# A change to a kernel

A Trainium2 kernel in raw Bass. Each change is traced through the code before it is run; then its result is given, and at the end why.

## The inputs

From the reference program:

~~~python
D_MODEL = 1024
BATCH = 1
SEQ = 256
DEPTH = 2
CHUNK = 64
N_MIXERS = 4
N_A = len(range(0, DEPTH, N_MIXERS))
N_B = len(range(1, DEPTH, N_MIXERS))
N_C = len(range(2, DEPTH, N_MIXERS))
N_D = len(range(3, DEPTH, N_MIXERS))
EPS = 1e-6
Q_BLOCK = 128
MLA_HEADS = 16
MLA_NOPE = 64
MLA_ROPE = 32
MLA_QK = MLA_NOPE + MLA_ROPE
MLA_V = 64
MLA_Q_RANK = 384
MLA_KV_RANK = 256
ROPE_BASE = 10000.0
ML_HEADS = 4
ML_QK = D_MODEL // 8
ML_V = D_MODEL // 4
GATE_CAP = 15.0
GLA_HEADS = 4
GLA_K = D_MODEL // 8
GLA_V = D_MODEL // 4
GLA_GATE_RANK = 16
GLA_TAU = 16.0
CONV_WIDTH = 31
D_FF = 4 * D_MODEL
N_A_LAYERS = DEPTH // 2
N_B_LAYERS = DEPTH - N_A_LAYERS
D_FF_2 = 2816
CONV_WIDTH_2 = 3
N_HEADS = 16
N_KV_GROUPS = 4
HEADS_PER_GROUP = N_HEADS // N_KV_GROUPS
HEAD_DIM = D_MODEL // N_HEADS
N_BRANCH = 3
CMP_BLOCK = 32
CMP_STRIDE = 16
CMP_HIDDEN = 2 * HEAD_DIM
SLC_BLOCK = 64
N_SELECT = 16
WINDOW = 512
N_BUCKETS = 32
MAX_EXACT = N_BUCKETS // 2
MAX_DISTANCE = 4096
NEG = -1e30
def setup_inputs(seed=0):
    out = dict(first_inputs(seed))
    for name, value in second_inputs(seed + 1).items():
        if name != "x":
            out[name + "_2"] = value
    return out
def setup_inputs(seed=0):
    import zlib
    import numpy as np
    out = dict(_drawn_inputs(seed))
    spreads = {}
    factors = {'norm_mix': 2.83,
     'mla_q_norm': 8.0,
     'mla_kv_norm': 8.0,
     'mla_q_gain': 8.0,
     'mla_k_gain': 8.0,
     'mlstm_head_norm': 6.938,
     'ffn1_norm_2': 8.0,
     'mix_norm_2': 3.63,
     'ffn2_norm_2': 21.486,
     'attn_q_norm_2': 27.336,
     'kv_norm_2': 26.603,
     'k_norm_2': 23.448,
     'cmp_pe_k_2': 106.845,
     'cmp_pe_v_2': 199.555,
     'rel_bias_2': 29.062}
    for name, (base, spread) in spreads.items():
        noise = np.random.default_rng([zlib.crc32(name.encode()), seed]).standard_normal(out[name].shape)
        drawn = base * np.exp(spread * noise) if base else spread * noise
        out[name] = __import__('jax').numpy.asarray(drawn.astype(out[name].dtype))
    for name, factor in factors.items():
        out[name] = (out[name] * factor).astype(out[name].dtype)
    return out
~~~

## The kernel

This version passes the check below. Parts that the changes do not touch are left out, as marked.

~~~python
from contextlib import ExitStack
import numpy as np
import concourse.bass as bass
from concourse import mybir
F32 = mybir.dt.float32
F32R = mybir.dt.float32r
ACT = mybir.ActivationFunctionType
ALU = mybir.AluOpType
AX_X = mybir.AxisListType.X
P = 128
S = 256
TB = S // P
# ... lines 13 to 21 left out
H, NOPE, ROPE, VD = 16, 64, 32, 64
QK = NOPE + ROPE
HALF = ROPE // 2
KQ, KKV = Q_RANK // P, KV_RANK // P
# ... lines 26 to 31 left out
G, HG, DH = 4, 4, 64
NC, CSTRIDE, CBLOCK = 15, 16, 32
# ... lines 34 to 66 left out
def constants():
# ... lines 68 to 71 left out
    put("blockdiag", np.kron(np.eye(2), np.ones((DH, DH))))
    put("causal", np.triu(np.ones((P, P))))
    put("select", np.kron(np.eye(MH), np.ones((1, P))))
# ... lines 75 to 82 left out
    hot[bucket, np.arange(2 * S)] = rel >= 0
    hot[BUCKETS] = np.where(rel < 0, NEG, 0.0)
    put("onehot", hot)
    freq = np.float32(10000.0) ** (-np.arange(HALF, dtype=np.float32) / np.float32(HALF))
    ang = (np.arange(S, dtype=np.float32)[:, None] * freq[None, :]).astype(np.float32)
    for name, f in (("cos", np.concatenate([np.cos(ang)] * 2, axis=1)), ("sin", np.concatenate([-np.sin(ang), np.sin(ang)], axis=1))):
        put(name, f.reshape(TB, P, ROPE).transpose(1, 0, 2).reshape(P, TB * ROPE))
    put("valid", (np.arange(S) >= CBLOCK - 1).astype(np.float32).reshape(TB, P).T)
    put("groups", np.kron(np.eye(G), np.ones((NC, 1))))
    at = CONST["onehot"]
    for tb in range(TB):
        c[QK + tb, at + tb * P:at + tb * P + 64] = 1.0
        c[QK + tb, at + S + tb * P + 64:at + S + (tb + 1) * P] = NEG
    return c
def build(nc, x_in, tiles, vecs, rows, consts, rel_bias, w1c_k, w1c_v, w2c_k, w2c_v, y_out):
    ctx = ExitStack()
    with ctx:
        def sb(name, shape, dt=F32):
            return ctx.enter_context(nc.sbuf_tensor(name, shape, dt))
        def sem(name):
            return ctx.enter_context(nc.semaphore(name))
        raw = [sb(f"raw{s}", [P, TILE]) for s in range(RING)]
        w_hi = [sb(f"w_hi{s}", [P, TILE], F32R) for s in range(RING)]
        w_lo = [sb(f"w_lo{s}", [P, TILE], F32R) for s in range(RING)]
        x = sb("x", [P, KD * S])
        scratch = sb("scratch", [P, 12 * S])
        half, fsum, sq = ([scratch[:, (4 * j + s) * S:(4 * j + s + 1) * S] for s in range(4)] for j in range(3))
        sil = [sb(f"sil{s}", [P, S]) for s in range(2)]
        vec = sb("vec", [P, N_VEC])
        row = sb("row", [P, N_ROW])
        con = sb("con", [P, N_CONST])
        ones = sb("ones", [P, P])
        eps = sb("eps", [P, 1])
        std = sb("std", [P, 64])
        rstd = sb("rstd", [P, 64])
        ssq = sb("ssq", [P, S])
        stdb = sb("stdb", [P, S])
        rb = sb("rb", [P, S])
        rs = sb("rs", [P, S])
        relb = sb("relb", [BUCKETS + 1, H])
        bias_row = sb("bias_row", [H, 2 * S])
        kT = sb("kT", [P, 4 * S])
        vtok = sb("vtok", [P, TB * 2 * G * (DH + 1) + P - DH - 1])
        kcT = sb("kcT", [P, G * NC])
        vc = sb("vc", [P, G * DH])
        sb("apart", [P, 120])
        with nc.sbuf_tensor("os", [P, KD * 2 * S], F32R) as os_:
            pass
        bias = sb("bias", [P, H * S])
        with nc.sbuf_tensor("w1c_all", [P, 2 * 16 * P], F32) as w1c_all:
            pass
        xs = sb("xs", [P, KD * 2 * S], F32R)
        sb("apart_h", [P, 128])
        with nc.sbuf_tensor("hs", [P, FF1 * 2 * S], F32R) as hs:
            pass
        arena = sb("arena", [P, FF1 * 2 * S])
        def part(at, n):
            return arena[:, at:at + n]
        psum = ctx.enter_context(nc.psum_tensor("psum", [P, 8 * BANK], F32))
        def bank(b, a=0, z=BANK, p=slice(None)):
            return psum[p, b * BANK + a:b * BANK + z]
        def const(name, a, z, p=slice(None)):
            at = CONST[name]
            return con[p, at + a:at + z]
        ident = const("ident", 0, P)
        STAT, RB = 4, 5
        tile_loaded = [sem(f"tile_loaded{s}") for s in range(RING)]
        hi_ready, lo_ready = sem("hi_ready"), sem("lo_ready")
        tile_done = sem("tile_done")
        out_read = sem("out_read")
        half_ready = sem("half_ready")
        vec_loaded, loaded = sem("vec_loaded"), sem("loaded")
        x_loaded = [sem(f"x_loaded{j}") for j in range(4)]
        n_gates = sem("n_gates")
        const_ready = sem("const_ready")
        ssq_ready = sem("ssq_ready")
        stat_done, std_ready = sem("stat_done"), sem("std_ready")
        sq_ready = sem("sq_ready")
        xhi_ready, xs_ready = sem("xhi_ready"), sem("xs_ready")
        hhi_ready, hs_ready = sem("hhi_ready"), sem("hs_ready")
# ... lines 163 to 168 stand in the diff
        head_sq, head_sum, head_std = sem("head_sq"), sem("head_sum"), sem("head_std")
        head_k, a_mask, a_rows, a_rope = sem("head_k"), sem("a_mask"), sem("a_rows"), sem("a_rope")
        cq_added = sem("cq_added")
        a_keys, pool_step = sem("a_keys"), sem("pool_step")
        a_st, a_turn, a_qkT, a_s, a_max, a_exp = (sem(f"a_{n}") for n in ("st", "turn", "qkT", "s", "max", "exp"))
        a_pT, a_pTs, a_pv, a_o = (sem(f"a_{n}") for n in ("pT", "pTs", "pv", "o"))
        o_turn = {n: sem(f"turn_{n}") for n in ("o_a", "o_m", "o_n")}
        m_gates, m_tanh, m_rows, m_at, m_cols, m_floor, m_bcd, m_st, m_logw, m_exp, m_ptd = (
            sem(f"m_{n}") for n in ("gates", "tanh", "rows", "at", "cols", "floor", "bcd", "st", "logw", "exp", "ptd"))
        m_one_, m_num, m_hd, m_sqd, m_stdd, m_gated = (sem(f"m_{n}") for n in ("one", "num", "hd", "sqd", "stdd", "gated"))
        c_loaded, c_loaded2, c_sqd, c_sum, c_std, c_bias, c_gelu, c_kc, c_kcsqd, c_kcss, c_kcstdd = (
            sem(f"c_{n}") for n in ("loaded", "loaded2", "sqd", "sum", "std", "bias", "gelu", "kc", "kcsqd", "kcss", "kcstdd"))
        c_flat_, c_swap, c_swapped = (sem(f"c_{n}") for n in ("flat", "swap", "swapped"))
        c_kn, c_kt, c_kT, c_hd, c_vcd, c_end = (sem(f"c_{n}") for n in ("kn", "kt", "kT", "hd", "vcd", "end"))
        n_gturn, n_sqd, n_sum, n_std_, n_root, n_scaled, n_turn, n_qTd, n_cs, n_clog, n_cexp, n_cTs, n_co = (
            sem(f"n_{n}") for n in ("gturn", "sqd", "sum", "std", "root", "scaled", "turn", "qTd", "cs", "clog", "cexp", "cTs", "co"))
        n_s, n_log, n_exp, n_pT, n_pTd, n_pv, n_od, n_added, n_oo = (
            sem(f"n_{n}") for n in ("s", "log", "exp", "pT", "pTd", "pv", "od", "added", "oo"))
        half0, hid0, sil0, n_half, n_hid, n_sil = {}, {}, {}, 0, 0, 0
        SCALED = ["down_0", "down_1", "out_0", "out_1", "out_2", "out_3"]
        for name, _, outs in STAGES:
            half0[name], hid0[name], sil0[name] = n_half, n_hid, n_sil
            kind = name.split("_")[0]
            if kind == "up":
                n_half += outs
            n_hid += {"up": outs, "glu": outs // 2, "cin": outs // 3}.get(kind, 0)
            n_sil += {"glu": outs // 2}.get(kind, 0)
        RES = [n for n, _, _ in STAGES if n.split("_")[0] in ("wo", "down", "out", "cout")]
        POOL_TILES = [(TILE0["uq"] + 2, TILE0["wo_a"] + RING), (TILE0["mv"] + RING, TILE0["wo_m"] + RING), (TILE0["nq"] + RING, TILE0["wo_n"] + RING)]
        DVE_TILES = [(0, POOL_TILES[0][0]), (POOL_TILES[0][1], POOL_TILES[1][0]), (POOL_TILES[1][1], POOL_TILES[2][0]), (POOL_TILES[2][1], N_TILES)]
        class Steps:
            def __init__(self):
                self.base, self.n = 0, 0
            def mark(self, ins):
                ins.then_inc(dve_step, 1)
                self.n += 1
                return self.base + self.n
        def at(t, start, n):
            return t[:, start:start + n] if isinstance(start, int) else t[:, bass.ds(start, n)]
        cqf = part(0, (KQ + KKV) * S)
        q_tok = part(2048, TB * H * QK)
        k_tok = part(2048 + 3072, TB * H * NOPE)
        v_tok = part(2048 + 5120, TB * H * (VD + 1))
        v3 = v_tok.rearrange("p (n c) -> p n c", c=VD + 1)
        o_tok = part(0, TB * H * VD)
        kr_tok = part(9248, TB * ROPE)
        ss = part(9312, 4 * H + 2)
        rope_t = [part(9408 + P * j, P) for j in range(2)]
        mscr = [part(9664 + 1024 * j, 1024) for j in range(3)]
        HEAD_SQ = [(k_tok[:, tb * 1024:(tb + 1) * 1024], NOPE, 2 * H + tb * H) for tb in range(TB)] + [(kr_tok, ROPE, 4 * H)]
        HEAD_SQ += [(q_tok[:, tb * 1536 + j * 768:tb * 1536 + (j + 1) * 768], QK, tb * H + j * 8) for j in range(2) for tb in range(TB)]
        prob = [part(9664 + 384 * j, 384) for j in range(2)]
        probT = [part(9664 + 768 + 384 * j, 384) for j in range(2)]
        q_st = [part(12736 + 768 * j, TB * 2 * QK) for j in range(2)]
        k_st = [part(12736 + 768 * j + 384, TB * 2 * QK) for j in range(2)]
        qkT = [part(14272 + 512 * j, 512) for j in range(2)]
        mx, nmx, rinv = ([part(15296 + 8 * j + 2 * u, TB) for u in range(4)] for j in range(3))
        turn_bank, score_bank = ([(OUT0["uv"] + j + k) % 4 for k in range(2)] for j in (0, 2))
        gq, gk = row[:, ROW["q_gain"]:ROW["q_gain"] + QK], row[:, ROW["k_gain"]:ROW["k_gain"] + QK]
        kr3 = kr_tok.rearrange("p (t h d) -> p t h d", t=TB, h=1)
        cos, sin = (con[:, CONST[n]:CONST[n] + TB * ROPE].rearrange("p (t d) -> p t d", t=TB) for n in ("cos", "sin"))
        def rotate(engine, then, v, heads):
            a, b = (t[:, 0:TB * heads * ROPE].rearrange("p (t h d) -> p t h d", t=TB, h=heads) for t in rope_t)
            c4, s4 = (t.unsqueeze(2).to_broadcast([P, TB, heads, ROPE]) for t in (cos, sin))
            engine.tensor_tensor(a, v, c4, ALU.mult)
            engine.tensor_tensor(b[:, :, :, 0:HALF], v[:, :, :, HALF:], s4[:, :, :, 0:HALF], ALU.mult)
            then(engine.tensor_tensor(b[:, :, :, HALF:], v[:, :, :, 0:HALF], s4[:, :, :, HALF:], ALU.mult))
            return engine.tensor_tensor(v, a, b, ALU.add)
        ASQ = part(2048, KD * S)
        def ahead(step, i, u, n):
            if not (isinstance(i, int) and 4 * i + u + n >= H):
                step(i + 1 if u + n >= 4 else i, (u + n) % 4)
        def heads_loop(engine, *steps_):
            def four(i):
                for u in range(4):
                    for step in steps_:
                        step(i, u)
            four(0)
            with engine.Fori(1, H // 4 - 1) as i:
                four(i)
# ... lines 249 to 257 left out
        m_row = [arena[0:MH, 6208 + j * S:6208 + (j + 1) * S] for j in range(8)]
# ... lines 259 to 333 left out
        def _(sp):
# ... lines 335 to 358 left out
        def _(pool):
            pool.memset(ones[:, :], 1.0).then_inc(const_ready, 1)
# ... lines 361 to 367 left out
            def stage(h, first):
                def cols(t, size):
# ... lines 370 to 374 left out
                then.n = first
                qs, ks = (t[h // 2 % 2].rearrange("p (t h d) -> p t h d", t=TB, h=2) for t in (q_st, k_st))
                rk = cols(rstd[:, 2 * H:4 * H], 1)
                gains = gq.unsqueeze(1).unsqueeze(1).to_broadcast([P, TB, 2, QK])
                pool.tensor_tensor(ks[:, :, :, 0:NOPE], cols(k_tok, NOPE), rk.to_broadcast([P, TB, 2, NOPE]), ALU.mult)
                pool.tensor_tensor(ks[:, :, :, NOPE:QK], kr3.to_broadcast([P, TB, 2, ROPE]), rk.to_broadcast([P, TB, 2, ROPE]), ALU.mult)
                then(pool.tensor_tensor(qs, cols(q_tok, QK), gains, ALU.mult))
                rotate(pool, then, qs[:, :, :, NOPE:QK], 2).then_inc(a_st, 1)
            pool.wait_ge(loaded, 16 * 3)
            for j in range(2):
                pool.tensor_copy(qkT[j][QK:QK + TB, :], const("onehot", 0, 2 * S, slice(QK, QK + TB))).then_inc(a_rows, 1)
# ... lines 386 to 423 left out
        def _(act):
# ... lines 425 to 442 left out
            def used(name, tiles_, first=0):
                for t in range(TILE0[name] + first, TILE0[name] + tiles_):
# ... lines 445 to 478 left out
            def up(name):
                t0, o0 = TILE0[name], OUT0[name]
                with act.Fori(0, FF1 // 4) as i:
                    for u in range(4):
# ... lines 483 to 488 left out
                        act.activation(at(hs, i * (8 * S) + u * 2 * S, S), fsum[b][:, :], ACT.Copy).then_inc(hhi_ready, 1)
            def glu(name, between=None):
                t0, o0 = TILE0[name], OUT0[name]
                between = between or {}
                def four(i):
                    for u in range(4):
# ... lines 495 to 498 left out
                        else:
                            act.activation(at(hs, i * (4 * S) + (u // 2) * 2 * S, S), fsum[(o0 + u) % 4][:, :],
# ... lines 501 to 509 left out
            def conv():
                name = "cin"
                t0, o0 = TILE0[name], OUT0[name]
                with act.Fori(0, KD // 4) as i:
                    for u in range(12):
                        split(t0 + u + RING, i * 3)
                        if u % 3 == 2:
                            m = u // 3
                            act.wait_ge(out_read, i * 12 + (o0 + u + 1))
                            act.activation(at(hs, i * (8 * S) + m * 2 * S, S), conv_y[m % 2], ACT.Copy).then_inc(hhi_ready, 1)
            def mla():
# ... lines 521 to 558 left out
                def turned(i, u):
                    act.wait_ge(a_turn, i * 4 + (u + 1))
                    act.activation(qkT[u % 2][0:QK, :], bank(turn_bank[u % 2], 0, 512, slice(0, QK)), ACT.Copy).then_inc(a_qkT, 1)
# ... lines 562 to 589 left out
            def mlstm():
# ... lines 591 to 599 left out
                act.activation(m_tf, m_nb, ACT.Ln, bias=ones[0:MH, 0:1]).then_inc(m_tanh, 1)
# ... lines 601 to 652 left out
            def other_rows(o):
                act.wait_ge(c_swap, o + 1)
                blk, g = c_blk[o // 2], 2 * (o % 2)
                act.activation(blk[0:DH, :, g + 1], by_step(bank(6 + o % 2, 0, S, slice(0, DH)), 0), ACT.Copy)
                act.activation(blk[DH:P, :, g], by_step(bank(6 + o % 2, 0, S, slice(DH, P)), 1), ACT.Copy).then_inc(c_swapped, 1)
# ... lines 658 to 811 left out
        def _(dve):
# ... lines 813 to 817 left out
            def take_lo(t, q=0):
# ... lines 819 to 821 left out
                if isinstance(q, int) and t + RING * q in (first for first, _ in DVE_TILES if first):
# ... lines 823 to 847 left out
            def plain(name, outs, dst, p=slice(None), lo=False, between=None):
# ... lines 849 to 856 left out
            def narrow(name, width, out_bank=None):
                b = OUT0[name] % 4
                dve.wait_ge(tile_done, TILE0[name] + 1)
                dve.tensor_copy(fsum[b][0:width, :], bank(out_bank or b, 0, S, slice(0, width))).then_inc(out_read, 1)
# ... lines 861 to 922 left out
            def h_lo(name, src, chunk, count):
                dve.wait_ge(hhi_ready, count)
                dve.tensor_tensor(at(hs, chunk + S, S), src, hi_of(at(hs, chunk, S)), ALU.subtract).then_inc(hs_ready, 1)
# ... lines 926 to 998 left out
            def mla():
# ... lines 1000 to 1008 left out
                first, second = (ASQ[:, 0:2 * KQ * S].rearrange("p (k s) -> p k s", s=KQ * S)[:, :, n * S:(n + 1) * S] for n in range(2))
                then(dve.tensor_tensor(first, first, second, ALU.add))
# ... lines 1011 to 1015 left out
                def head_sums(n):
                    src, d, first = HEAD_SQ[n]
                    w = src.shape[-1]
                    dve.wait_ge(head_sq, n + 1)
                    dve.tensor_reduce(ss[:, first:first + w // d], mscr[n % 3][:, 0:w].rearrange("p (n d) -> p n d", d=d), AX_X, ALU.add)\
# ... lines 1021 to 1043 left out
                dve.tensor_scalar(bias_row[:, :], bank(6, 0, 2 * S, slice(0, H)), -1.0, None, ALU.mult).then_inc(bias_done, 1)
# ... lines 1045 to 1079 left out
                def outputs(i, u):
# ... lines 1081 to 1083 left out
                    first = i * (4 * VD) + u * VD
                    o = o3[:, :, first:first + VD] if isinstance(i, int) else o3[:, :, bass.ds(first, VD)]
# ... lines 1086 to 1101 left out
            def mlstm():
# ... lines 1103 to 1105 left out
                for o, (dst, b) in enumerate(((m_ti, "b_i"), (m_tf, "b_f"))):
                    k = OUT0["mgate"] + o
                    dve.wait_ge(tile_done, TILE0["mgate"] + o + 1)
                    dve.tensor_tensor(dst, bank(k % 4, 0, S, slice(0, MH)), rb[0:MH, :], ALU.mult).then_inc(out_read, 1)
# ... lines 1110 to 1187 left out
            def nsa_kv():
# ... lines 1189 to 1206 left out
                for o in range(4):
# ... lines 1208 to 1212 left out
                    for e, own in enumerate((g, g + 1)):
                        rows = slice(e * DH, (e + 1) * DH)
# ... lines 1215 to 1237 left out
            def compressed():
# ... lines 1239 to 1244 left out
                for e in range(2):
                    rows = slice(e * DH, (e + 1) * DH)
# ... lines 1247 to 1252 left out
                dve.tensor_tensor(vc[0:n, :].rearrange("p (g d) -> p g d", g=G),
                                  bank(7, 0, DH, slice(0, n)).unsqueeze(1).to_broadcast([n, G, DH]),
                                  const("groups", 0, G, slice(0, n)).unsqueeze(2).to_broadcast([n, G, DH]), ALU.mult).then_inc(c_end, 1)
            def nsa():
# ... lines 1257 to 1281 left out
                def compressed_logits(g):
                    views = [(cl3[tb][:, 8 * g:8 * g + 8, 0:c], c, first) for tb, (c, first) in enumerate(((NC0, 9), (NC, 1)))]
                    for tb, (cl, c, first) in enumerate(views):
                        raw_ = bank(n_bank[tb], SIDE, BANK).rearrange("p (j x) -> p j x", j=4)[:, :, 0:2 * NC]
                        ins = dve.tensor_tensor(cl.rearrange("p (j e) c -> p j e c", e=2),
                                                raw_.rearrange("p j (e c) -> p j e c", e=2)[:, :, :, 0:c],
                                                b4[:, 8 * g:8 * g + 8, first:first + c, CSTRIDE - 1].rearrange("p (j e) c -> p j e c", e=2),
                                                ALU.add)
                    then(ins)
                    for tb, (cl, c, _) in enumerate(views):
                        ins = dve.tensor_reduce(cmx3[:, tb, 8 * g:8 * g + 8], cl, AX_X, ALU.min)
                    then(ins)
                    for tb, (cl, c, _) in enumerate(views):
# ... lines 1295 to 1299 left out
                def compressed_scales(g):
                    dve.wait_ge(n_cexp, 2 * g + 2)
                    mine = slice(8 * g, 8 * g + 8)
                    for tb, c in enumerate((NC0, NC)):
                        ins = dve.tensor_reduce(crs3[:, tb, mine], cl3[tb][:, mine, 0:c], AX_X, ALU.add)
                    then(ins)
                    then(dve.reciprocal(crs3[:, :, mine], crs3[:, :, mine]))
                    then(dve.tensor_tensor(csc3[:, :, mine], crs3[:, :, mine], gate4[:, :, mine, 0], ALU.mult))
                    valid = const("valid", 0, TB).unsqueeze(2).to_broadcast([P, TB, 8])
                    then(dve.tensor_tensor(csc3[:, :, mine], csc3[:, :, mine], valid, ALU.mult))
                def compressed_outputs(g, tb):
                    if g:
                        dve.wait_ge(n_oo, 4)
                    src = psum[:, 0:4 * BANK].rearrange("p (b c) -> p b c", b=4)[:, :, SIDE:].rearrange("p b (e d) -> p b e d", e=2)
                    dve.tensor_tensor(n_oc[:, tb * 512:(tb + 1) * 512].rearrange("p (b e d) -> p b e d", b=4, e=2), src,
                                      csc3[:, tb, 8 * g:8 * g + 8].rearrange("p (b e) -> p b e", b=4).unsqueeze(3).to_broadcast([P, 4, 2, DH]),
                                      ALU.mult).then_inc(n_co, 1)
                def logits(k, e):
                    h = 2 * k + e
                    dve.wait_ge(n_s, h + 1)
                    if k >= 2:
                        dve.wait_ge(n_exp, h - 3)
                    for tb, (a, z) in enumerate([(0, P), (P, 3 * P)]):
                        table = bias[:, h * S + (P if tb == 0 else 0):(h + 1) * S]
                        for br in range(2):
                            m = 2 * tb + br
                            ins = dve.tensor_tensor_reduce(out=n_l[h % 4][:, br * 384 + a:br * 384 + z], in0=bank(n_bank[2 * e + br], a, z), in1=table,
                                                           scale=1.0, scalar=3.0e38, op0=ALU.add, op1=ALU.min,
                                                           accum_out=n_mn[h % 4][:, m:m + 1])
                    ins.then_inc(n_log, 1)
                def outputs(k, e):
                    h = 2 * k + e
                    dve.wait_ge(n_pv, h + 1)
                    pv = bank(6 + e).rearrange("p (n c) -> p n c", c=P)
                    ri, sc = n_ri[h % 4], n_sc[h % 4]
                    then(dve.reciprocal(ri.unsqueeze(2), pv[:, :, DH:DH + 1]))
                    then(dve.tensor_tensor(sc.rearrange("p (t b) -> p t b", b=2), ri.rearrange("p (t b) -> p t b", b=2),
                                           gate4[:, :, h, 1:3], ALU.mult))
                    if h >= 4:
                        dve.wait_ge(n_added, h - 3)
                    dve.tensor_tensor(n_br[h % 4].rearrange("p (n d) -> p n d", d=DH), pv[:, :, 0:DH],
                                      sc.unsqueeze(2).to_broadcast([P, 4, DH]), ALU.mult).then_inc(n_od, 1)
                dve.tensor_scalar(n_nr, rstd[:, 0:TB], -1.0, None, ALU.mult).then_inc(n_root, 1)
                then(dve.tensor_scalar(n_nr8, rstd[:, 0:TB], -DH ** -0.5, None, ALU.mult))
                dve.memset(n_cl[0], 0.0)
                dve.memset(n_cpT, 0.0)
                evacuate(0)
                query_sums(0)
                query_scales(0)
                dve.wait_ge(bias_in, 16 * (P // COPIES))
                evacuate(1)
                logits(0, 0)
                query_sums(1)
                narrow("ngate", 3 * H, 6)
                dve.wait_ge(n_cs, TB)
                compressed_logits(0)
                logits(0, 1)
                query_scales(1)
                for k in range(PAIRS):
                    if k + 1 < PAIRS:
                        logits(k + 1, 0)
                        dve.wait_ge(n_s, 2 * k + 4)
                        g, step = divmod(k + 1, 4)
                        if step == 0:
                            compressed_logits(g)
                        if step == 1:
                            compressed_turned(g)
                        if step >= 2:
                            compressed_outputs(g, step - 2)
                    if k:
                        outputs(k - 1, 0)
                    if k + 1 < PAIRS:
                        logits(k + 1, 1)
                    if k:
                        outputs(k - 1, 1)
                    if k == 0:
                        gates()
                    if k % 4 == 0:
                        compressed_scales(k // 4)
                out_lo("o_n", range(2))
# ... lines 1380 to 1385 stand in the diff
                rest_x(lo_part(xs, k), x[:, k * S:(k + 1) * S], vec[:, g:g + 1], hi_part(xs, k), k + 1)
                if k == 1:
                    take_lo(0)
            take_lo(1)
            def squares(chunks, others, out=None):
                a, b = (ASQ[:, r[0] * S:r[1] * S] for r in (chunks, others))
                return dve.tensor_tensor(a if out is None else out, a, b, ALU.add)
            dve.wait_ge(sq_ready, 4)
            then(squares((0, 2), (2, 4)))
            take_lo(2)
            dve.wait_ge(sq_ready, KD)
            then(squares((4, 6), (6, 8)))
            then(squares((0, 2), (4, 6)))
            squares((0, 1), (1, 2), ssq[:, :]).then_inc(ssq_ready, KD + 1)
            take_lo(3)
            take_lo(4)
            norm("mix_0")
            mla()
            residual_one("wo_a")
            norm("ffn_0")
            up("up_0")
            residual("down_0", 4)
            norm("mix_1")
            mlstm()
            residual_one("wo_m")
            norm("ffn_1")
            up("up_1")
            residual("down_1", 4)
            norm("pre_0")
            glu("glu_0")
            residual("out_0", FF2_TILES)
            norm("mid_0")
            conv()
            residual_one("cout")
            norm("post_0")
            glu("glu_1")
            residual("out_1", FF2_TILES)
            norm("kvn")
            nsa_kv()
            glu("glu_2", {0: keys, 6: keys_turned, 11: compression_bias, 17: compressed})
            residual("out_2", FF2_TILES)
            norm("mid_1")
            nsa()
            residual_one("wo_n")
            norm("post_1")
            glu("glu_3")
            residual("out_3", FF2_TILES)
        @block.tensor
        def _(pe):
            def odd_matmul(b=7):
                pe.matmul(bank(b, 448, 508), const("blockdiag", 0, P), ones[:, 0:60], start=True, stop=True)
            def narrow_product(out_bank, lhs, k, src, first, last, inside=None):
                s, c = lhs
                x_hi, x_lo = src[:, k * 2 * S:k * 2 * S + S], src[:, k * 2 * S + S:(k + 1) * 2 * S]
                out = bank(out_bank, 0, S)
                pe.matmul(out, w_hi[s][:, c:c + P], x_hi, start=first, stop=False)
                pe.matmul(out, w_hi[s][:, c:c + P], x_lo, start=False, stop=False)
                if inside:
                    inside()
                return pe.matmul(out, w_lo[s][:, c:c + P], x_hi, start=False, stop=last)
            def sums(name):
                if name == "cq":
                    pe.wait_ge(cq_added, 1)
                    for tb in range(TB):
                        for k, col in ((0, 4), (KQ, 6)):
                            ins = pe.matmul(bank(STAT, col + tb, col + tb + 1), ASQ[:, k * S + tb * P:k * S + (tb + 1) * P], ones[:, 0:1],
                                            start=True, stop=True)
                else:
                    pe.wait_ge(ssq_ready, SSQ0[name] + KD + 1)
                    if name == "mix_0":
                        pe.wait_ge(const_ready, 3)
                    if name in TO_ROWS:
                        ins = pe.matmul(bank(RB, 0, S), ones[:, :], ssq[:, :], start=True, stop=True)
                    if name in TO_COLUMNS:
                        for tb in range(TB):
                            ins = pe.matmul(bank(STAT, tb, tb + 1), ssq[:, tb * P:(tb + 1) * P], ones[:, 0:1], start=True, stop=True)
                ins.then_inc(stat_done, 1)
            def feature(name, outs, xs_name, src=xs, norm_=None, between=None, norm_at=0, odd=False):
                between = between or {}
                t0, o0 = TILE0[name], OUT0[name]
# ... lines 1466 to 1561 left out
            def turn_narrow(name, width):
                pe.wait_ge(out_read, OUT0[name] + 1)
                f = fsum[OUT0[name] % 4][0:width, :]
                for tb in range(TB):
                    ins = pe.transpose(bank(7, tb * width, (tb + 1) * width), f[:, tb * P:(tb + 1) * P], const("ident", 0, width, slice(0, width)))
# ... lines 1567 to 1579 left out
            def mla():
# ... lines 1581 to 1584 left out
                pe.matmul(bank(6, 0, 2 * S, slice(0, H)), relb[:, :], const("onehot", 0, 2 * S, slice(0, BUCKETS + 1)), start=True, stop=True)\
# ... lines 1586 to 1589 left out
                def turn(i, u):
# ... lines 1591 to 1594 left out
                    for n, src in enumerate((q_st, k_st)):
                        src = src[u // 2].rearrange("p (t h d) -> p t h d", t=TB, h=2)
                        for tb in range(TB):
                            at_ = (n * TB + tb) * P
                            ins = pe.transpose(bank(turn_bank[u % 2], at_, at_ + P, slice(0, QK)), src[:, tb, u % 2, :], ident)
# ... lines 1600 to 1632 left out
                warm(8, 6)
# ... lines 1634 to 1647 left out
            def mlstm():
# ... lines 1649 to 1655 left out
                def scores(h):
                    if h >= 2:
                        pe.wait_ge(m_logw, h - 1)
                    pe.matmul(bank(4 + h % 2, 0, S), const("select", h * P, (h + 1) * P, slice(0, MH)), m_ng, start=True, stop=True)\
# ... lines 1660 to 1711 left out
            def compressed():
# ... lines 1713 to 1717 left out
                pe.matmul(bank(7, 0, DH, slice(0, G * NC)), c_hid[1], w2c[1][:, 0:DH], start=True, stop=True).then_inc(c_vcd, 1)
# ... lines 1719 to 1721 left out
            def nsa():
# ... lines 1723 to 1731 left out
                def compressed_scores(g):
                    for j in range(4):
                        for tb in range(TB):
                            at_ = (4 * g + j) * S + tb * P
                            ins = pe.matmul(bank(n_bank[tb], SIDE + j * 32, SIDE + j * 32 + 2 * NC), n_qTa[:, at_:at_ + P],
# ... lines 1737 to 1739 left out
                def compressed_turn(g):
                    pe.wait_ge(n_cexp, 2 * g + 2)
                    for tb in range(TB):
                        for j in range(2):
                            cols = (2 * g + j) * G * NC
                            pe.transpose(bank(2 * tb + j, SIDE, BANK, slice(0, G * NC)), n_cl[tb][:, cols:cols + G * NC], ident)
# ... lines 1746 to 1750 left out
                def score(k, e, br, q0, q1, k1, at_):
                    rows = slice(e * DH, (e + 1) * DH)
                    key0 = (br * 2 + k % 2) * S
                    return pe.matmul(bank(n_bank[2 * e + br], at_, at_ + k1), n_qTa[rows, k * S + q0:k * S + q1],
# ... lines 1755 to 1765 left out
                    if step >= 2:
                        compressed_values(g, step - 2)
                    for block in BLOCKS:
                        for e in range(2):
                            ins = score(k, e, *block)
                            if block == BLOCKS[-1]:
                                ins.then_inc(n_s, 1)
                def turn_probs(k, e):
                    h = 2 * k + e
                    pe.wait_ge(n_exp, h + 1)
                    for br in range(2):
                        if h:
                            pe.wait_ge(n_pTd, 2 * h + br - 1)
                        if h == 4:
                            pe.wait_ge(n_qTd, 4)
                        for n in range(3):
                            col = br * 384 + n * P
                            ins = pe.transpose(bank(4 + br, n * P, (n + 1) * P), n_p[e][:, col:col + P], ident)
                        ins.then_inc(n_pT, 1)
                def values(k, e):
                    h, w = 2 * k + e, (2 * k + e) % G
                    pe.wait_ge(n_pTd, 2 * h + 2)
                    if k:
                        pe.wait_ge(n_od, h - 1)
                    if h == 1:
                        pe.wait_ge(n_gates, 1)
                    for tb, blocks in enumerate((((0, 0),), ((1, 0), (2, 1)))):
                        for br in range(2):
                            at_ = (2 * tb + br) * P
                            for n, (block, sb_) in enumerate(blocks):
                                first_v = ((sb_ * 2 + br) * G + w) * (DH + 1)
                                ins = pe.matmul(bank(6 + e, at_, at_ + P), n_pTs[h % 4][:, br * 384 + block * P:br * 384 + (block + 1) * P],
                                                vtok[:, first_v:first_v + P], start=n == 0, stop=n == len(blocks) - 1)
                    ins.then_inc(n_pv, 1)
                def first_scores(e):
                    for block in BLOCKS:
                        ins = score(0, e, *block)
                    ins.then_inc(n_s, 1)
                def gate_product():
                    t = TILE0["ngate"]
                    pe.wait_ge(lo_ready, t + 1)
                    for k in range(KD):
                        ins = narrow_product(6, (t % RING, k * P), k, xs, k == 0, k == KD - 1)
                    ins.then_inc(tile_done, 1)
                token_major("nq", 2, KD, xs_name="mid_1", norm_="mid_1", between={13: lambda: turn_queries(0)})
                pe.wait_ge(c_end, 2)
                pe.wait_ge(n_qTd, 2)
                first_scores(0)
                gate_product()
                pe.wait_ge(out_read, OUT0["nq"] + 4)
                pe.wait_ge(n_log, 1)
                compressed_scores(0)
                first_scores(1)
                turn_narrow("ngate", 3 * H).then_inc(n_gturn, 1)
                for k in range(PAIRS):
                    if k == 0:
                        turn_probs(0, 0)
                    if k == 1:
                        values(0, 0)
                    if k + 1 < PAIRS:
                        scores(k + 1)
                    if k == 2:
                        turn_queries(1)
                        values(1, 0)
                    if k:
                        turn_probs(k, 0)
                    if k > 2:
                        values(k - 1, 0)
                    if k == PAIRS - 1:
                        pe.wait_ge(n_log, H)
                        turn_outputs("o_n", no_tok, (n_oo, 1), range(2))
                    if k == 2:
                        values(1, 1)
                    turn_probs(k, 1)
                    if k not in (0, 2):
                        values(k - 1, 1)
                values(PAIRS - 1, 0)
                values(PAIRS - 1, 1)
                turn_outputs("o_n", no_tok, (n_oo, 1), range(2, 4))
            def turn_others(name, src, ready):
# ... lines 1846 to 1856 stand in the diff
            residual("down_0", FF1 // BLK, FF1, hs, after(hs_ready, hid0["up_0"]))
            mlstm()
            residual_one("wo_m", os_, after(xs_ready, XS0["o_m"]),
                         {3: lambda: turn_outputs("o_m", m_h, (m_gated, 2), [4, 5, 6]),
                          4: lambda: turn_outputs("o_m", m_h, (m_gated, 2), [7])})
            feature("up_1", FF1, "ffn_1", norm_="ffn_1", odd=True)
            residual("down_1", FF1 // BLK, FF1, hs, after(hs_ready, hid0["up_1"]))
            feature("glu_0", 2 * FF2, "pre_0", norm_="pre_0", odd=True)
            residual("out_0", FF2_TILES, FF2, hs, after(hs_ready, hid0["glu_0"]))
            feature("cin", 3 * KD, "mid_0", norm_="mid_0", odd=True)
            residual_one("cout", hs, after(hs_ready, hid0["cin"]), odds=False)
            feature("glu_1", 2 * FF2, "post_0", norm_="post_0", odd=True)
            residual("out_1", FF2_TILES, FF2, hs, after(hs_ready, hid0["glu_1"]))
            nsa_kv()
            feature("glu_2", 2 * FF2, "pre_1", os_, between={2: lambda: swap_rows(3), 6: keys_turned, 10: compress, 13: compressed, 15: compressed_sums})
            residual("out_2", FF2_TILES, FF2, hs, after(hs_ready, hid0["glu_2"]))
            nsa()
            residual_one("wo_n", os_, after(xs_ready, XS0["o_n"]), {c: lambda c=c: turn_outputs("o_n", no_tok, (n_oo, 1), [c + 4]) for c in range(KD - 4)})
            feature("glu_3", 2 * FF2, "post_1", norm_="post_1", odd=True)
            residual("out_3", FF2_TILES, FF2, hs, after(hs_ready, hid0["glu_3"]))
def feature_tiles(w):
    k, m = w.shape[0] // P, w.shape[1] // P
    per = -(-k // BLK)
    out = np.zeros((m, P, per * BLK, P), np.float32)
    out[:, :, :k] = w.reshape(k, P, m, P).transpose(2, 1, 0, 3)
    return out.reshape(m, P, per, TILE).transpose(0, 2, 1, 3).reshape(m * per, P, TILE)
def token_tiles(w):
    k, g = w.shape[0] // P, w.shape[1] // 512
    out = np.zeros((-(-k * g // 2) * 2, P, 512), np.float32)
    out[:k * g] = w.reshape(k, P, g, 512).transpose(2, 0, 1, 3).reshape(k * g, P, 512)
    return out.reshape(-1, 2, P, 512).transpose(0, 2, 1, 3).reshape(-1, P, TILE)
def by_rows(w):
    return np.ascontiguousarray(w.reshape(-1, P, w.shape[1]).transpose(1, 0, 2).reshape(P, -1))
def narrow_tile(w):
    out = np.zeros((P, KD, P), np.float32)
    out[:, :, :w.shape[1]] = w.reshape(KD, P, -1).transpose(1, 0, 2)
    return out.reshape(1, P, TILE)
def interleave(*ws):
    k = ws[0].shape[0]
    return np.stack([w.reshape(k, -1, P) for w in ws], axis=2).reshape(k, -1)
_OUT = ((D, S), "float32")
def kernel(**inputs):
    import concourse.bacc as bacc
    from concourse.bass_utils import run_bass_kernel_spmd
    a = {n: np.asarray(v) for n, v in inputs.items()}
    heads = np.array([g * HG + hg for hg in range(HG) for g in range(G)])
    w_ukv = a["mla_w_ukv"][0].reshape(KV_RANK, H, NOPE + VD)
    w_dkv = a["mla_w_dkv"][0]
    m_in, w_if = a["mlstm_w_in"][0], a["mlstm_w_if"][0]
    mqk = 2 * MH * MQK
    kv = a["w_kv_2"].reshape(D, 3, 2, G, DH)
    wq = a["attn_w_q_2"][0]
    glu, out, mlp1, mlp2 = {}, {}, a["ffn_w1"], a["ffn_w2"]
    for n, (which, layer) in enumerate((("ffn1", 0), ("ffn2", 0), ("ffn1", 1), ("ffn2", 1))):
        w = a[f"{which}_w_in_2"][layer]
        glu[n] = feature_tiles(interleave(w[:, :FF2 * P], w[:, FF2 * P:]))
        out[n] = feature_tiles(a[f"{which}_w_out_2"][layer])
    w_cin = a["conv_w_in_2"][0]
    stream = [
        feature_tiles(a["mla_w_dq"][0]), feature_tiles(w_dkv[:, :KV_RANK]), narrow_tile(w_dkv[:, KV_RANK:]),
        token_tiles(w_ukv[:, :, :NOPE].reshape(KV_RANK, -1)), token_tiles(a["mla_w_uq"][0]),
        token_tiles(w_ukv[:, :, NOPE:].reshape(KV_RANK, -1)), feature_tiles(a["mla_w_o"][0]),
        feature_tiles(mlp1[0]), feature_tiles(mlp2[0]),
        narrow_tile(w_if[:, :MH]), narrow_tile(w_if[:, MH:]), feature_tiles(m_in[:, :mqk]),
        token_tiles(m_in[:, mqk:mqk + MH * MV]), token_tiles(m_in[:, mqk + MH * MV:]), feature_tiles(a["mlstm_w_o"][0]),
        feature_tiles(mlp1[1]), feature_tiles(mlp2[1]),
        glu[0], out[0], feature_tiles(interleave(w_cin[:, D:2 * D], w_cin[:, 2 * D:], w_cin[:, :D])),
        feature_tiles(a["conv_w_out_2"][0]), glu[1], out[1],
        token_tiles(kv[:, 1:, :, :, :].transpose(0, 2, 1, 3, 4).reshape(D, -1)),
        feature_tiles(kv[:, 0].reshape(D, -1)), glu[2], out[2],
        token_tiles(wq[:, :H * DH].reshape(D, H, DH)[:, heads].reshape(D, -1)),
        narrow_tile(wq[:, H * DH:].reshape(D, H, 3)[:, heads].reshape(D, -1)),
        feature_tiles(a["attn_w_o_2"][0].reshape(H, DH, D)[heads].reshape(D, D)), glu[3], out[3],
    ]
    tiles = np.concatenate(stream)
    assert tiles.shape[0] == N_TILES
    vecs = np.zeros((P, N_VEC), np.float32)
    def put(name, v):
        v = v.reshape(-1, min(P, v.shape[-1])).T
        vecs[:v.shape[0], VEC[name]:VEC[name] + v.shape[1]] = v
# ... lines 1937 to 1958 left out
~~~

## The check

Each version is built for the chip and then run in the instruction-level simulator with its race detector on. The run must end, and the outputs must be finite and agree with the reference within bounds. A version can fail by a data race, a semaphore race, a deadlock, NaN or inf, wrong values, a read of memory that it has not written, or a refusal by the build. The simulator fills memory that was never written with NaN and refuses most reads of bytes that still belong to an earlier tile.

## Change 1, to the kernel above

~~~diff
--- before.py
+++ after.py
@@ -163,6 +163,7 @@
         sil_ready, sil_scaled = sem("sil_ready"), sem("sil_scaled")
         x_ready = sem("x_ready")
         dve_step = sem("dve_step")
+        filler_ready = sem("filler_ready")
         stored = sem("stored")
         row_ready = sem("row_ready")
         bias_done, bias_out, bias_in = sem("bias_done"), sem("bias_out"), sem("bias_in")
@@ -1380,6 +1381,7 @@
                 outputs(PAIRS - 1, 0)
                 outputs(PAIRS - 1, 1)
                 out_lo("o_n", range(2, KD))
+            dve.memset(arena[:, 5120:6144], 0.0).then_inc(filler_ready, 1)
             dve.wait_ge(vec_loaded, 16)
             for k in range(KD):
                 g = VEC["mix_0"] + k
@@ -1846,11 +1848,34 @@
                 return {c: lambda c=c: turn_outputs(name, src, ready, [c + 3]) for c in range(KD - 3)}
             def after(event, first):
                 return lambda c: (event, first + c + 1)
+            def odd_matmul_of(t, b=6):
+                pe.matmul(bank(b, 448, 508), t[:, :], t[:, 0:60], start=True, stop=True)
             def warm(n, b=7):
                 for _ in range(n):
                     pe.matmul(bank(b, 0, P), ones[:, :], ones[:, :], start=True, stop=True)
             pe.wait_ge(const_ready, 1)
-            warm(24)
+            warm(12)
+            pe.wait_ge(filler_ready, 1)
+            first = 5136
+            def filler(n, gap, cols=P, width=S, at_=0):
+                w0, m0 = first + at_, first + 256 + at_ + gap
+                for _ in range(n):
+                    pe.matmul(bank(7, 0, width, slice(0, cols)), hs[:, w0:w0 + cols], hs[:, m0:m0 + width], start=True, stop=True)
+            for gap in range(0, P, 16):
+                filler(9, gap)
+                odd_matmul_of(ones)
+                filler(9, gap)
+            for gap in range(0, P, 16):
+                filler(7, gap, width=2 * S)
+                odd_matmul_of(ones)
+                filler(7, gap, width=2 * S)
+            for gap in range(0, P, 32):
+                for _ in range(4):
+                    filler(1, gap, width=2 * S)
+                    filler(1, gap)
+            filler(9, 80, cols=64)
+            filler(7, 80, cols=64, width=2 * S)
+            filler(9, 80, cols=96)
             mla()
             residual_one("wo_a", os_, after(xs_ready, XS0["o_a"]), {0: lambda: turn_outputs("o_a", o_tok, (a_o, H - 1), [6]), 1: lambda: turn_outputs("o_a", o_tok, (a_o, H), [7])})
             feature("up_0", FF1, "ffn_0", norm_="ffn_0", odd=True)
~~~

### Trace

1. The hunks, in order.
 - Hunk 1 adds one semaphore, `filler_ready`.
 - Hunk 2 adds a DVE memset of `arena[:, 5120:6144]` to 0.0 ahead of the `vec_loaded` wait, incrementing `filler_ready` by 1.
 - Hunk 3 adds `odd_matmul_of` (bank 6, columns 448 to 508). It cuts `warm(24)` to `warm(12)` (bank 7, columns 0 to 128), adds a PE wait on `filler_ready`, sets `first = 5136`, and adds `filler` matmuls that read `hs` and write bank 7. All of this precedes `mla()`.

2. Semaphore supply. The printed declarations come to about 116 plus the small `RING` term. The Trainium skill gives 256 per NeuronCore, of which some are reserved; that one more fits is likely. `filler_ready` has one increment, from the DVE memset, and one wait, `pe.wait_ge(filler_ready, 1)`. No other printed line uses the name.

3. Can the new wait hang? The producer is placed after the definitions in the DVE block and before `dve.wait_ge(vec_loaded, 16)`. The calls inside `nsa()` just above it in the diff are in that function's body, and the function is called much later. No printed DVE wait precedes the memset. PE first waits on `const_ready` 1, which Pool's opening `pool.memset(ones[:, :], 1.0).then_inc(const_ready, 1)` supplies. There is no cycle.

4. Who writes the bytes that `hs` reads? No line writes `hs` under that name before the fillers. `hs` is allocated inside a `with` whose body is `pass`, after `apart_h`. On exit it is freed, and the next allocation is `arena = sb("arena", [P, FF1 * 2 * S])`. Both have the same element count at 4 bytes each, so with a stack-like allocation they begin at the same address. Column c of `hs` is then column c of `arena`. The rest of the kernel uses the two as one region at different phases. The filler reads therefore meet the memset's zeros if the indices stay within 5120 to 6144.

5. Ranges by hand. `w0 = 5136 + at_` with `at_=0`, so weights occupy 5136 to 5264.
 - First group: first trip gap 0 reads moving columns 5392 to 5648. Middle trip gap 64 reads 5456 to 5712. Last trip gap 112 reads 5504 to 5760.
 - Second group, width 512: gap 0 reads 5392 to 5904, and gap 112 reads 5504 to 6016.
 - Third group has gaps 0, 32, 64 and 96; the last wide one ends at 6000.
 - The tail with gap 80 reads 5472 to 5984 when wide.
 The largest end is 6016, below 6144, and the smallest start is 5136, above 5120. Every byte read was zeroed, and the wait on `filler_ready` covers the memset's completion because the increment rides on the memset itself.

6. Operand shapes. Weights are `[128, cols]` with cols 128, 64 or 96. Moving is `[128, 256]` or `[128, 512]`. Output is `bank(7, 0, width, slice(0, cols))`, so 512 fp32 is exactly one 2 KiB bank and the output starts at partition 0. Both operands are F32R, a pairing the kernel already uses in `narrow_product`. A column count of 96 writes three whole quadrants. `odd_matmul_of(ones)` takes fp32 `ones[:, :]` and `ones[:, 0:60]` into 60 columns of bank 6, the shape `odd_matmul` already has, and both operands are fp32.

7. Is an F32R read of bytes written as F32 a refusal? The memset goes through `arena`, an F32 tensor, and the matmul reads through `hs`, whose printed writers (`act.activation(at(hs, ...))`, `dve.tensor_tensor(at(hs, ...))`) write it as F32R. If the builder demands a rounded producer and resolves producers by address, it could object. If it does so by tensor, only F32R writers appear. The Trainium skill does not say which, or that such a check exists. The value 0.0 is exact in either format, so no numerical issue follows. This stays as residual risk.

8. Do later writers of columns 5136 to 6016 race with PE's reads?
 - `ASQ = part(2048, KD * S)` covers 2048 to 4096, clear of the range. This matters because ASQ is used during the same opening phase.
 - `cqf` covers 0 to 1280.
 - `q_tok` covers 2048 to 5120 and ends exactly where the memset begins.
 - `k_tok = part(2048 + 3072, ...)` covers 5120 to 7168 and does overlap.
 `k_tok` holds the product of a token tile, so its evacuation depends on a PE matmul issued in `mla()` after every filler. The evacuation lines are left out, but evacuated data cannot exist before that product's signal. The Trainium skill says matmuls start and complete in program order, so a signal from a later matmul also covers the filler reads. Pool's early write goes to `qkT` at 14272 and up, well away.

9. Does the memset land on live data? It is early on DVE, before any product exists, and `k_tok` is written only later. The DVE evacuation follows on the same queue with a PE semaphore chain between them: memset, `filler_ready`, PE, product signal, write. That orders the overlapping writes too.

10. PSUM. Banks 6 and 7 are written by PE only in this span. The first printed reader of bank 6 is DVE's `bias_row` scaling, which follows PE's matmul into `bank(6, 0, 2 * S, ...)` with `start=True`. That product overwrites whatever the fillers left in the partitions that `bias_row` scaling reads. Fillers also use `start=True, stop=True`, so nothing accumulates across them, and they precede every real group, so no open group's bits are cleared. Could another engine be touching bank 7 meanwhile? The unchanged `warm` wrote it in the same position, and a reader would need a later PE product.

11. Names. `first` becomes a local of the tensor block. `narrow_product` and `after` take `first` as a parameter, and the printed nested PE functions do not read it as a free name. `filler` reads it as intended. `odd_matmul` keeps its own name beside `odd_matmul_of`.

12. Removing twelve warm matmuls removes no wait or increment, so no count shifts. `dve_step` and the `then` chain are untouched because the memset increments its own semaphore.

13. Weighing. No certain fault emerges. The riskiest new access is the F32R read of `hs[:, 5136:...]`, backed by the zeroed `arena[:, 5120:6144]` and closed by `pe.wait_ge(filler_ready, 1)` together with the shared allocation. The remaining risk is a builder rule on rounded F32R producers, with a far smaller one in the hidden lines. The results feed nothing, so the expected outcome is a pass with unchanged values.

Verdict before the run: it passes the check (chance of passing: 82 in 100).

### Result

The version read memory that it had not written, or went out of bounds.

~~~text
RuntimeError: Attempt to read data for sbuf tensor hs (id: 45) accessed memory that's potentially conflicting with
  - arena (line 101, 
~~~

## Trying a fix

The message says that a read of sbuf tensor `hs` touched memory conflicting with `arena`; the text is cut after "line 101". The only early write to those bytes is `dve.memset(arena[:, 5120:6144], 0.0)`, so they belong to `arena`. PE passes `filler_ready` and `filler` then reads `hs[:, 5136:5264]` and `hs[:, 5392:5648]` through the other tensor. The two share addresses, as step 4 of the trace argues, but the simulator keeps the bytes with the tensor that wrote them. The memset line set this off. A repair that keeps the reads through `hs` has to write the zeros through `hs`. Reading through `arena` instead would turn the F32R fillers into F32 ones. The subtract form of `h_lo` already writes F32R into `hs`, so `ones` minus `ones` supplies rounded zeros once `const_ready` reaches 1.

~~~diff
--- before.py
+++ after.py
@@ -1382,5 +1382,7 @@
                 outputs(PAIRS - 1, 1)
                 out_lo("o_n", range(2, KD))
-            dve.memset(arena[:, 5120:6144], 0.0).then_inc(filler_ready, 1)
+            dve.wait_ge(const_ready, 1)
+            ones8 = ones[:, :].unsqueeze(1).to_broadcast([P, 8, P])
+            dve.tensor_tensor(hs[:, 5120:6144].rearrange("p (a b) -> p a b", b=P), ones8, ones8, ALU.subtract).then_inc(filler_ready, 1)
             dve.wait_ge(vec_loaded, 16)
             for k in range(KD):
~~~

The write now goes through `hs` and covers 8 * 128 = 1024 columns, 5120 to 6144, so every filler read up to 6016 finds bytes written by `hs` as F32R. The new DVE wait depends on Pool's opening memset alone, as PE's does. Later `k_tok` writes through `arena` take the bytes back after PE's products, as in later phases. What remains is a left-out line that reads `arena` columns in this range before writing them, or a further fault in the fillers; both look small. Chance of passing: 80 in 100.

The patched version passed the check.

The run confirms that zeros written through `hs` satisfy the check; the patched version was not run on a chip. The fillers read the same zeros as before, so the patch only quiets the check. It keeps the whole change, but DVE now waits for `const_ready` before this write, which the old memset did not need. That no earlier write touches the columns, and how `k_tok` is later evacuated, are guesses at left-out lines. So is the claim that the new wait depends on Pool's opening memset alone: PE later waits for `const_ready` 3, and the other increments are not printed.

## Why change 1 failed

Two tensors laid over the same SBUF bytes are not interchangeable for this check: most reads, those of these matmuls among them, must go through the tensor that last wrote the bytes. The message names the two tensors, and the check's statement speaks of bytes that belong to an earlier tile. That the last writer decides is inferred from these and from the pass of the patch. Before the change the printed opening of the PE block read only `ones`, so no read there met bytes owned by another tensor.

The repair changes which tensor owns the zeros. Their value and their order before the fillers were already right, so it satisfies the check and cures no chip fault. On a chip, where only addresses count, the failing version would read those zeros, given equal bases: only the checker objects (not run on hardware).

The trace in hindsight. Step 4 went wrong. It established that no line writes `hs` under that name before the fillers. It then concluded "The filler reads therefore meet the memset's zeros", which treats the address as the whole question. Comparing the name in `arena[:, 5120:6144]` with the name in `hs[:, w0:w0 + cols]` would have shown the mismatch before the run. In the printed code, `hs` is written through `at(hs, ...)` before its matmuls read it.

Step 7 came near, but asked only about F32R rounding and left the risk there. Step 13 named the right access as riskiest, then closed it with the semaphore and the shared allocation, neither of which changes the owner.

Step 2's total is slightly high: the printed declarations, comprehensions included, come to 112 plus `RING` before the change and 113 plus `RING` with `filler_ready`. Its conclusion that one more fits is borne out, since the patched version keeps `filler_ready` and passes.

To carry over. When a change adds a read through one of several tensors laid over the same SBUF bytes, check that the last write before it went through that same tensor, because this simulator tracks the owner by tensor as well as the bytes.
